# LayerNorm mean rebuilt: residual tiles summed on the Vector engine, then an fp32 matmul, in place of sixteen hi/lo matmuls

A Trainium2 kernel in raw Bass, reviewed for correctness before it was run.

## The reference

~~~python
import math
import jax
import jax.numpy as jnp
from jax import lax
import numpy as np
D_MODEL = 1024
BATCH = 1
SEQ = 512
DEPTH = 2
N_HEADS = 4
HEAD_DIM = D_MODEL // N_HEADS
BLOCK = 128
D_FF = 2816
N_EXPERTS = 8
TOP_K = 2
D_FF_EXPERT = D_FF // 4
PLE_DIM = 256
N_A = DEPTH // 2
N_B = DEPTH - N_A
N_DENSE = (DEPTH + 1) // 2
N_MOE = DEPTH // 2
DEEPNORM_ALPHA = (2.0 * DEPTH) ** 0.25
DEEPNORM_BETA = (8.0 * DEPTH) ** -0.25
FORGET_BIAS_INIT = 2.0
LN_EPS = 1e-5
kernel_name = "yoco_stickbreak_fox_moe_deepnorm"
def layer_norm(x, g, b):
    xf = x.astype(jnp.float32)
    mu = jnp.mean(xf, axis=-1, keepdims=True)
    var = jnp.mean(jnp.square(xf - mu), axis=-1, keepdims=True)
    y = (xf - mu) * lax.rsqrt(var + LN_EPS) * g.astype(jnp.float32) + b.astype(jnp.float32)
    return y.astype(x.dtype)
def split_heads(t):
    b, s, _ = t.shape
    return t.reshape(b, s, N_HEADS, HEAD_DIM).transpose(0, 2, 1, 3)
def merge_heads(o):
    b, h, s, dh = o.shape
    return o.transpose(0, 2, 1, 3).reshape(b, s, h * dh)
def stick_breaking_attention(q, k, v):
    b, h, s_len, _ = q.shape
    nb = s_len // BLOCK
    scale = 1.0 / math.sqrt(HEAD_DIM)
    r = jnp.arange(BLOCK)
    tri_in = (r[:, None] > r[None, :]).astype(jnp.float32)
    outs = []
    for bi in range(nb):
        lo, hi = bi * BLOCK, (bi + 1) * BLOCK
        nk = bi + 1
        z = jnp.einsum('bhqd,bhkd->bhqk', q[:, :, lo:hi], k[:, :, :hi]).astype(jnp.float32) * scale
        mask = jnp.arange(hi)[None, :] < (lo + r)[:, None]
        log_1m = jnp.where(mask, -jax.nn.softplus(z), 0.0)
        lb = log_1m.reshape(b, h, BLOCK, nk, BLOCK)
        tail_in = jnp.einsum('bhqnj,js->bhqns', lb, tri_in)
        rb = jnp.arange(nk)
        tri_x = (rb[:, None] > rb[None, :]).astype(jnp.float32)
        tail_x = jnp.einsum('bhqm,mn->bhqn', jnp.sum(lb, axis=-1), tri_x)
        tail = (tail_in + tail_x[..., None]).reshape(b, h, BLOCK, hi)
        a = jnp.where(mask, jnp.exp(jax.nn.log_sigmoid(z) + tail), 0.0)
        outs.append(jnp.einsum('bhqk,bhkd->bhqd', a.astype(v.dtype), v[:, :, :hi]))
    return merge_heads(jnp.concatenate(outs, axis=2))
def forgetting_attention(q, k, v, c):
    s_len = q.shape[2]
    nb = s_len // BLOCK
    scale = 1.0 / math.sqrt(HEAD_DIM)
    r = jnp.arange(BLOCK)
    outs = []
    for bi in range(nb):
        lo, hi = bi * BLOCK, (bi + 1) * BLOCK
        z = jnp.einsum('bhqd,bhkd->bhqk', q[:, :, lo:hi], k[:, :, :hi]).astype(jnp.float32) * scale
        z = z + c[:, :, lo:hi, None] - c[:, :, None, :hi]
        mask = jnp.arange(hi)[None, :] <= (lo + r)[:, None]
        w = jax.nn.softmax(jnp.where(mask, z, -jnp.inf), axis=-1)
        outs.append(jnp.einsum('bhqk,bhkd->bhqd', w.astype(v.dtype), v[:, :, :hi]))
    return merge_heads(jnp.concatenate(outs, axis=2))
def swiglu(x, w_gu, w_down):
    g, u = jnp.split(x @ w_gu, 2, axis=-1)
    return (jax.nn.silu(g) * u) @ w_down
def moe_swiglu(x, w_router, w_gu, w_down):
    logits = jnp.einsum('bsd,de->bse', x, w_router).astype(jnp.float32)
    top_val, top_idx = lax.top_k(logits, TOP_K)
    gates = jax.nn.softmax(top_val, axis=-1)
    gate_full = jnp.einsum('bsk,bske->bse', gates,
                           jax.nn.one_hot(top_idx, N_EXPERTS, dtype=jnp.float32))
    gate_full = gate_full.astype(x.dtype)
    out = jnp.zeros_like(x)
    for e in range(N_EXPERTS):
        out = out + gate_full[..., e:e + 1] * swiglu(x, w_gu[e], w_down[e])
    return out
def setup_inputs(seed: int = 0) -> dict:
    key = jax.random.key(seed)
    ks = jax.random.split(key, 20)
    d = D_MODEL
    f32 = jnp.float32
    sd = d ** -0.5
    beta = DEEPNORM_BETA
    nrm = lambda k, shape: jax.random.normal(k, shape, f32)
    x = nrm(ks[0], (BATCH, SEQ, d))
    p = nrm(ks[1], (DEPTH, BATCH, SEQ, PLE_DIM))
    qkv_col_scale = jnp.concatenate([jnp.ones((2 * d,), f32), jnp.full((d,), beta, f32)])
    a_w_qkv = nrm(ks[2], (N_A, d, 3 * d)) * sd * qkv_col_scale
    a_w_o = nrm(ks[3], (N_A, d, d)) * sd * beta
    kvf_col_scale = jnp.concatenate([jnp.ones((d,), f32), jnp.full((d,), beta, f32),
                                     jnp.ones((N_HEADS,), f32)])
    kvf_w = nrm(ks[4], (d, 2 * d + N_HEADS)) * sd * kvf_col_scale
    kvf_b_f = FORGET_BIAS_INIT + 0.1 * nrm(ks[5], (N_HEADS,))
    b_w_q = nrm(ks[6], (N_B, d, d)) * sd
    b_w_o = nrm(ks[7], (N_B, d, d)) * sd * beta
    ffn_w_gu = nrm(ks[8], (N_DENSE, d, 2 * D_FF)) * sd
    ffn_w_down = nrm(ks[9], (N_DENSE, D_FF, d)) * (D_FF ** -0.5) * beta
    moe_w_router = nrm(ks[10], (N_MOE, d, N_EXPERTS)) * sd
    moe_w_gu = nrm(ks[11], (N_MOE, N_EXPERTS, d, 2 * D_FF_EXPERT)) * sd
    moe_w_down = nrm(ks[12], (N_MOE, N_EXPERTS, D_FF_EXPERT, d)) * (D_FF_EXPERT ** -0.5) * beta
    ple_w_proj = nrm(ks[13], (DEPTH, PLE_DIM, d)) * (PLE_DIM ** -0.5) * beta
    ple_w_gate = nrm(ks[14], (DEPTH, d, d)) * sd
    ln_g = 1.0 + 0.02 * nrm(ks[15], (DEPTH, 2, d))
    ln_b = 0.02 * nrm(ks[16], (DEPTH, 2, d))
    return {"x": x, "p": p, "a_w_qkv": a_w_qkv, "a_w_o": a_w_o,
            "kvf_w": kvf_w, "kvf_b_f": kvf_b_f, "b_w_q": b_w_q, "b_w_o": b_w_o,
            "ffn_w_gu": ffn_w_gu, "ffn_w_down": ffn_w_down,
            "moe_w_router": moe_w_router, "moe_w_gu": moe_w_gu, "moe_w_down": moe_w_down,
            "ple_w_proj": ple_w_proj, "ple_w_gate": ple_w_gate,
            "ln_g": ln_g, "ln_b": ln_b}
def reference(x, p, a_w_qkv, a_w_o, kvf_w, kvf_b_f, b_w_q, b_w_o,
              ffn_w_gu, ffn_w_down, moe_w_router, moe_w_gu, moe_w_down,
              ple_w_proj, ple_w_gate, ln_g, ln_b):
    d = D_MODEL
    k_sh = v_sh = c_sh = None
    for i in range(DEPTH):
        if i < N_A:
            q, k, v = jnp.split(x @ a_w_qkv[i], 3, axis=-1)
            mix = stick_breaking_attention(split_heads(q), split_heads(k), split_heads(v))
            mix = mix @ a_w_o[i]
        else:
            if i == N_A:
                kvf = x @ kvf_w
                k_sh = split_heads(kvf[..., :d])
                v_sh = split_heads(kvf[..., d:2 * d])
                log_f = jax.nn.log_sigmoid(kvf[..., 2 * d:].astype(jnp.float32)
                                           + kvf_b_f.astype(jnp.float32))
                c_sh = jnp.cumsum(log_f.transpose(0, 2, 1), axis=-1)
            j = i - N_A
            q = split_heads(x @ b_w_q[j])
            mix = forgetting_attention(q, k_sh, v_sh, c_sh) @ b_w_o[j]
        x = layer_norm(DEEPNORM_ALPHA * x + mix, ln_g[i, 0], ln_b[i, 0])
        if i % 2 == 0:
            ff = swiglu(x, ffn_w_gu[i // 2], ffn_w_down[i // 2])
        else:
            ff = moe_swiglu(x, moe_w_router[i // 2], moe_w_gu[i // 2], moe_w_down[i // 2])
        x = layer_norm(DEEPNORM_ALPHA * x + ff, ln_g[i, 1], ln_b[i, 1])
        x = x + (p[i] @ ple_w_proj[i]) * jax.nn.sigmoid(x @ ple_w_gate[i])
    return x
_drawn_inputs = setup_inputs
def setup_inputs(seed=0):
    import zlib
    import numpy as np
    out = dict(_drawn_inputs(seed))
    spreads = {}
    factors = {'kvf_b_f': 64.0}
    for name, (base, spread) in spreads.items():
        noise = np.random.default_rng([zlib.crc32(name.encode()), seed]).standard_normal(out[name].shape)
        drawn = base * np.exp(spread * noise) if base else spread * noise
        out[name] = jnp.asarray(drawn.astype(out[name].dtype))
    for name, factor in factors.items():
        out[name] = (out[name] * factor).astype(out[name].dtype)
    return out
~~~

## The kernel before

This version passed the check below.

Parts that the change does not touch are left out, as marked.

~~~python
from contextlib import ExitStack
import concourse.bass as bass
from concourse import mybir
F32 = mybir.dt.float32
R32 = mybir.dt.float32r
U32 = mybir.dt.uint32
I32 = mybir.dt.int32
ACT = mybir.ActivationFunctionType
ALU = mybir.AluOpType
AX = mybir.AxisListType
P = 128
SEQ = 512
D = 1024
KD = D // P
TT = SEQ // P
H = 4
DH = D // H
DT = DH // P
FF = 2816
KF = FF // P
NE = 8
FE = 704
FC = (3 * P, FE - 3 * P)
KE = -(-FE // P)
FE_LAST = FE - (KE - 1) * P
PD = 256
KP = PD // P
DEPTH = 2
ALPHA = (2.0 * DEPTH) ** 0.25
SCALE = 1.0 / float(DH) ** 0.5
EPS = 1e-5
NEG = -1e30
BIG = 3e38
RAW = 4
SPLIT = 2
DEEP = 4
CH = 1536
WID = [SEQ - n * P for n in range(TT)]
OFF = [sum(WID[:n]) for n in range(TT)]
TRI = sum(WID)
PHASES = [
# ... lines 42 to 46 left out
BASE, SIZE, COUNT, NEXT_SIZE = {}, {}, {}, {}
# ... lines 48 to 52 left out
CHUNKS = _at
assert all(b % RAW == 0 for b in BASE.values())
PROJ_BANKS = [(0, 2, 6, 4), (0, 2, 0, 2)]
SLOT_TILES = (NE + 1) * TT
def by_tiles(eng, count, body):
    with eng.If(count < 2):
        body(1)
    with eng.Else():
        with eng.If(count < 3):
            body(2)
        with eng.Else():
            body(4)
def experts(nc, eng):
    return nc.Fori(0, NE, engines=[eng.engine], hint_back_edge=True, head_slot={eng.engine: 0})
L0 = BASE["moe"]
SLOTS = 6
# ... lines 69 to 82 left out
OUT_HI, _n = {}, 0
for _name in ("q0", "k0", "gu", "q1", "k1"):
    OUT_HI[_name] = _n
    _n += COUNT[_name]
EARLY = ("q0", "o0", "gu", "gate0", "q1", "o1")
VALUES = ("v0", "v1")
LAG = 3
GATED = {"gu": 0, "gate0": KF, "gate1": KF + KD}
def ahead_of(name, j, q):
    if name in EARLY and isinstance(q, int) and RAW * q + j < BASE[name] + 2:
        return [j + 2] if j == 0 else []
    return [j + 1]
def quads(eng, name, step, peel=False):
    first, rounds = BASE[name] // RAW, COUNT[name] // RAW
    start = 1 if name in EARLY else 0
    end = rounds - 1 if peel else rounds
    def straight(i0, i1):
        for i in range(i0, i1):
            for j in range(RAW):
                step(first + i, i, j, i == rounds - 1 and j == RAW - 1)
    if end - start > 2:
        straight(0, start)
        with eng.Fori(start, end) as i:
            for j in range(RAW):
                step(first + i, i, j, False)
        straight(end, rounds)
    else:
        straight(0, rounds)
def build(nc, x, p, a_w_qkv, a_w_o, kvf_w, kvf_b_f, b_w_q, b_w_o, ffn_w_gu, ffn_w_down,
          moe_w_router, moe_w_gu, moe_w_down, ple_w_proj, ple_w_gate, ln_g, ln_b, out):
    with ExitStack() as ctx:
        base = (nc.sbuf_base + 63) // 64 * 64
        place = [base]
# ... lines 116 to 124 left out
        def sem(name):
            return ctx.enter_context(nc.semaphore(name))
        x_exact = sb("x_exact", [P, KD, SEQ])
        work0 = place[0]
        x_hi = sb("x_hi", [P, KD, SEQ], R32)
        x_lo = sb("x_lo", [P, KD, SEQ], R32)
        raw = [sb(f"raw{i}", [P, CH]) for i in range(RAW)]
        w_hi = [sb(f"w_hi{i}", [P, CH], R32) for i in range(SPLIT)]
        w_lo = [sb(f"w_lo{i}", [P, CH], R32) for i in range(SPLIT)]
        ring = raw + [at(f"ring{i}", [P, CH], F32, base + 6 * i * 1024) for i in range(SLOTS - RAW)]
        ident = sb("ident", [P, P])
        ones = sb("ones", [P, P])
        mean_f = sb("mean_f", [P, P])
        mean_r = sb("mean_r", [P, P], R32)
        neg_ones = sb("neg_ones", [P, P], R32)
        neg_incl = sb("neg_incl", [P, P], R32)
        cum = sb("cum", [P, P])
        keep = sb("keep", [P, P])
        floor_a = sb("floor_a", [P, P])
        clip_b = sb("clip_b", [P, P])
        ln_rows = sb("ln_rows", [64, P])
        ln_cols = sb("ln_cols", [P, 64])
        w_f = sb("w_f", [P, KD, H])
        w_r = sb("w_r", [P, KD, NE])
        b_f = sb("b_f", [P, H])
        zb = at("zb", [P, TRI], F32, place[0])
        ln_a = at("ln_a", [P, TRI], F32, place[0])
        sp_wide = at("sp_wide", [P, SEQ], F32, place[0] + 4 * TRI)
        g_row = at("g_row", [P, D], F32, place[0])
        p_tok = sb("p_tok", [P, TT, PD])
        f_row = at("f_row", [H, SEQ], F32, place[0])
        b_row = at("b_row", [P, D], F32, place[0])
        h_tmp = [sb(f"h_tmp{i}", [P, SEQ]) for i in range(2)]
        eps = sb("eps", [P, 1])
        head_rows = sb("head_rows", [P, H])
        f_abs = sb("f_abs", [P, TT, H])
        f_pre = sb("f_pre", [P, TT, H])
        neg_max = sb("neg_max", [P, TT])
        row_sum = sb("row_sum", [P, TT])
        row_inv = sb("row_inv", [P, TT])
        logits = sb("logits", [P, TT, NE])
        top = sb("top", [P, TT, NE])
        top_at = sb("top_at", [P, TT, NE], U32)
        top_f = sb("top_f", [P, TT, 2])
        g_diff = sb("g_diff", [P, TT])
        g_exp = sb("g_exp", [P, TT])
# ... lines 171 to 183 left out
        G = (place[0] + 63) // 64 * 64
        KB = 1024
# ... lines 186 to 248 left out
        WB = [(m + 1) * P for m in range(TT)]
        OB = [sum(WB[:m]) for m in range(TT)]
        bank = [ctx.enter_context(nc.psum_tensor(f"bank{i}", [P, 512], F32)) for i in range(8)]
        x_dram = nc.dram_tensor("x_dram", (SEQ, D), F32, kind="Internal").ap()
        y_dram = nc.dram_tensor("y_dram", (2 * SEQ + P, D), F32, kind="Internal").ap()
# ... lines 254 to 262 left out
        chunk_done = sem("chunk_done")
        drained = sem("drained")
        out_hi = sem("out_hi")
        gated = sem("gated")
        hidden = sem("hidden")
        built = sem("built")
        consts = sem("consts")
        turned = sem("turned")
        turned_out = sem("turned_out")
        turned_hi = sem("turned_hi")
        turned_lo = sem("turned_lo")
        summed = sem("summed")
        y_hi_ready = sem("y_hi_ready")
        mean_done = sem("mean_done")
        centred = sem("centred")
        squared = sem("squared")
        var_done = sem("var_done")
        std_ready = sem("std_ready")
        rstd_ready = sem("rstd_ready")
        normed = sem("normed")
        shifted = sem("shifted")
        affine = sem("affine")
        x_ready = sem("x_ready")
        embedded = sem("embedded")
        proj_out = sem("proj_out")
# ... lines 288 to 377 left out
        BUILT = 8
        CONSTS = 2
        block = ctx.enter_context(nc.Block())
        @block.sync
        def _(sp_eng):
            def slot_free(q, j):
                sp_eng.wait_ge(lo_ready, 4 * q + j - RAW + 1)
            def from_cols(w, col0, k=KD, n=P):
                def step(q, i, j, last):
                    if not isinstance(q, int) or q > 0:
                        slot_free(q, j)
# ... lines 389 to 399 left out
            def v_step(w, col0):
                wv = w.rearrange("(g k p) n -> g p k n", p=P, g=2)
                def step(q, i, j, last):
                    slot_free(q, j)
                    sp_eng.dma_start(flat(j, 4, 256), wv[j % 2][:, :, bass.ds(col0 + (2 * i + j // 2) * 256, 256)]
# ... lines 405 to 496 left out
        def _(pool):
# ... lines 498 to 516 left out
            pool.iota(place_f[:, :, :], pattern=[[SEQ, 2], [P, TT]], base=0, channel_multiplier=1,
                      allow_small_or_imprecise_dtypes=True).then_inc(built, 1)
            pool.wait_ge(mix_lo, 2 * KD)
            pool.iota(lane_ids[:, :], pattern=[[1, P]], base=0, channel_multiplier=0,
                      allow_small_or_imprecise_dtypes=True).then_inc(built, 1)
            pool.iota(tile_ids[:, :], pattern=[[1, SLOT_TILES]], base=0, channel_multiplier=0,
                      allow_small_or_imprecise_dtypes=True).then_inc(built, 1)
            pool.iota(spare[:, :], pattern=[[0, 1]], base=2 * SEQ, channel_multiplier=1,
                      allow_small_or_imprecise_dtypes=True).then_inc(built, 1)
            pool.wait_ge(list_ready, 1)
            pool.wait_ge(rows_stored, 16)
# ... lines 528 to 557 left out
        def _(pe):
# ... lines 559 to 568 left out
            def free_of(value):
                if not isinstance(value, int) or value > 0:
                    pe.wait_ge(drained, value)
            def tiles(name, m_hi, m_lo, ahead=0, slots=SPLIT, arriving=None, between={}, mixed_before=None):
                def step(q, i, j, last):
                    if arriving is not None and isinstance(i, int) and i == 0 and j < 2:
                        if j:
# ... lines 576 to 615 left out
                weights(BASE[VALUES[l]] // RAW + c // RAW, c % RAW)
                if c % 2 == 0 and (l or c):
                    pe.wait_ge(v_ready, 2 * H * l + 2 * (c // 2))
                for t in range(TT):
                    for k in range(4):
                        w, kk = slice(k * 256, (k + 1) * 256), c % 2 * 4 + k
                        mm = mm3(bank[4 + t // 2][:, t % 2 * 256:(t % 2 + 1) * 256], x_hi[:, kk, t * P:(t + 1) * P],
                                 x_lo[:, kk, t * P:(t + 1) * P], w_hi[c % 2][:, w], w_lo[c % 2][:, w],
                                 kk == 0 and t % 2 == 0, kk == KD - 1)
                    if t == 1 and c % 2:
                        mm.then_inc(v_half, 1)
                mm.then_inc(chunk_done, 1)
            def mean(n, k):
                name, per = (("o0", 1), ("down", 2), ("o1", 1))[n]
                pe.wait_ge(drained, DRAINED[name] + per * (k + 1))
                pe.matmul(bank[4][:, :], mean_r[:, :], x_hi[:, k, :], start=k == 0, stop=False)
                mm = pe.matmul(bank[4][:, :], mean_r[:, :], x_lo[:, k, :], start=False, stop=k == KD - 1)
                if k == KD - 1:
                    mm.then_inc(mean_done, 1)
            def variance(n):
                for k in range(KD):
                    pe.wait_ge(squared, KD * n + k + 1)
                    pe.matmul(bank[5][:, :], mean_f[:, :], sq[k % 2][:, :], start=k == 0, stop=k == KD - 1
                              ).then_inc(var_done, 1)
            def turn_p(layer):
                pe.wait_ge(p_loaded, 16 * (layer + 1))
                for k in range(KP):
                    for t in range(TT):
                        mm = pe.transpose(bank[6 + k][:, t * P:(t + 1) * P], p_tok[:, t, k * P:(k + 1) * P], ident[:, :])
                    mm.then_inc(turned, 1)
            def embed(layer):
                pe.wait_ge(turned_lo, KD + KP * (layer + 1))
                name = f"proj{layer}"
                def step(q, i, j, last):
                    weights(q, j)
                    free_of(DRAINED[name] + (0 if layer == 0 else max(0, j - 1)))
# ... lines 652 to 683 left out
            def scores_a(h):
                for g, n in enumerate(reversed(range(TT))):
                    if h:
                        pe.wait_ge(a_ready, TT * (h - 1) + g + 1)
                    else:
                        pe.wait_ge(drained, DRAINED["k0"] + 4 + g + 1)
                        pe.wait_ge(masks, 1)
                    for d in range(DT):
# ... lines 692 to 694 left out
                    pe.matmul(bank[g][:, 0:P], turn_r[:, :], mask_r[:, :], start=False, stop=True,
                              skip_group_check=True).then_inc(z_done, 1)
            def sp_part(h, n, i):
                return narrow[h][i][:, OFF[n] - SEQ:OFF[n] - SEQ + WID[n]] if n else wide[h][i][:, :]
# ... lines 699 to 721 left out
                        mm = mm3(bank[6 + d][:, n * P:], v_hi[:, n, c], v_lo[:, n, c], sp_part(h, n, 0), sp_part(h, n, 1),
                                 n == 0, n == TT - 1)
                mm.then_inc(mixed, DT)
            scores_a(0)
            for h in range(H):
                value_chunk(0, 2 * h)
                tails_a(h)
                value_chunk(0, 2 * h + 1)
                if h + 1 < H:
                    scores_a(h + 1)
                mix_a(h)
            tiles("o0", q_hi, q_lo, mixed_before=0)
            for k in range(KD):
                mean(0, k)
            variance(0)
            tiles("gu", x_hi, x_lo, arriving=0)
            def down_step(q, i, j, last):
                weights(q, j)
                if j % 2 == 0:
                    free_of(DRAINED["down"] + 4 * i + j - 2)
                for k in range(KF // 2):
                    w, kk = slice(k * P, (k + 1) * P), j % 2 * (KF // 2) + k
                    mm = mm3(bank[j // 2][:, :], w_hi[j % 2][:, w], w_lo[j % 2][:, w], h_hi[:, kk, :], h_lo[:, kk, :],
                             kk == 0, kk == KF - 1)
                mm.then_inc(chunk_done, 1)
            pe.wait_ge(drained, DRAINED["down"])
            quads(pe, "down", down_step)
            turn_p(0)
            for k in range(KD):
                mean(1, k)
            variance(1)
            embed(0)
            tiles("gate0", x_hi, x_lo, arriving=KD)
            tiles("q1", x_hi, x_lo, arriving=2 * KD)
            pe.wait_ge(small_loaded, 48)
            pe.wait_ge(embedded, KD)
            for k in range(KD):
                mm = pe.matmul(bank[4][0:H, :], w_f[:, k, :], x_exact[:, k, :], start=k == 0, stop=k == KD - 1)
            mm.then_inc(f_done, 1)
            def turn_f():
                pe.wait_ge(f_step, 1)
                for t in range(TT):
# ... lines 764 to 773 left out
            def scores_b(h):
                pe.wait_ge(sides_ready, h + 1)
                for m in range(TT):
                    if h:
                        pe.wait_ge(wt_ready, TT * (h - 1) + m + 1)
                    else:
                        pe.wait_ge(drained, DRAINED["k1"] + 4 + m + 1)
                    for d in range(DT):
                        f = DT * h + d
# ... lines 783 to 786 left out
                    pe.matmul(bank[m][:, m * P:WB[m]], turn_r[:, :], mask_r[:, :],
                              start=False, stop=True, skip_group_check=True).then_inc(z2_done, 1)
            def turn_b(h):
                for m in range(TT):
# ... lines 791 to 803 left out
                        mm = mm3(bank[6 + d][:, n * P:], v_hi[:, n, c], v_lo[:, n, c], wt[:, n, DT * h, n * P:],
                                 wt[:, n, DT * h + 1, n * P:], n == 0, n == TT - 1)
                mm.then_inc(mixed, DT)
            scores_b(0)
            for h in range(H):
                value_chunk(1, 2 * h)
                turn_b(h)
                value_chunk(1, 2 * h + 1)
                if h + 1 < H:
                    scores_b(h + 1)
                mix_b(h)
            tiles("o1", q_hi, q_lo, mixed_before=KD)
            for k in range(KD):
                mean(2, k)
            variance(2)
            for k in range(KD):
                pe.wait_ge(affine, 2 * KD + k + 1)
                mm = pe.matmul(bank[5][0:NE, :], w_r[:, k, :], x_exact[:, k, :], start=k == 0, stop=k == KD - 1)
            mm.then_inc(router_done, 1)
            def turn_rows(t):
                if t >= 2:
                    pe.wait_ge(rows_copied, t - 1)
                for k in range(KD):
                    mm = pe.transpose(bank[t % 2 * 2 + k // 4][:, k % 4 * P:(k % 4 + 1) * P],
                                      x_exact[:, k, t * P:(t + 1) * P], ident[:, :])
                mm.then_inc(rows_turned, 1)
# ... lines 830 to 856 left out
            pe.wait_ge(tiles_ready, 1)
            pe.wait_ge(drained, DRAINED["turn"])
            def count(e):
                return pe.value_load(tiles_i[0:1, bass.ds(e, 1)], min_val=1, max_val=TT)
# ... lines 861 to 868 left out
            def turn_x(e, count_e):
                def body(n):
                    pe.wait_ge(first_turned, e + 1)
                    pe.nop().then_inc(xg_turned, share(0, n))
                    for t in range(1, n):
                        if t >= 2:
# ... lines 875 to 980 left out
        def _(act):
            def split_hi(q, j, n, last64=None):
# ... lines 983 to 985 left out
                if last64 is None:
                    act.copy(w_hi[j % 2][:, 0:n], raw[j][:, 0:n]).then_inc(hi_ready, 1)
                else:
                    act.wait_ge(last_loaded[j // 2], last64)
                    act.copy(w_hi[j % 2][:, 0:1024], raw[j][:, 0:1024])
                    act.copy(w_hi[j % 2][0:FE_LAST, 1024:1536], raw[j][0:FE_LAST, 1024:1536]).then_inc(hi_ready, 1)
            def second_early(name):
                split_hi(BASE[name] // RAW, 1, SIZE[name])
# ... lines 994 to 997 left out
            def deep_ahead(q, i, j):
                if 4 * i + j + DEEP - 1 < COUNT["gate1"]:
                    c = 4 * q + j + DEEP - 1
                    act.wait_ge(raw_loaded[c % RAW], 16 * (c // RAW + 1))
                    act.wait_ge(chunk_done, c + 1 - DEEP)
                    act.copy(w_hi[c % DEEP][:, 0:SIZE["gate1"]], raw[c % RAW][:, 0:SIZE["gate1"]]).then_inc(hi_ready, 1)
            def tiles_hi(name, dst, scale=1.0, between={}):
                def step(q, i, j, last):
                    ahead(name, q, j, last)
                    act.wait_ge(chunk_done, 4 * q + j + 1)
# ... lines 1008 to 1010 left out
                quads(act, name, step, peel=True)
            def split_value(l, c):
                c += BASE[VALUES[l]]
                split_hi(c // RAW, c % RAW, KD * P)
            def value_hi(l, g):
                for b in range(2):
                    if b:
                        act.wait_ge(chunk_done, BASE[VALUES[l]] + 2 * g + 2)
                    else:
                        act.wait_ge(v_half, H * l + g + 1)
                    act.copy(v_hi[:, 2 * b:2 * b + 2, g * 256:(g + 1) * 256],
                             bank[4 + b][:, :].rearrange("p (t n) -> p t n", t=2)).then_inc(v_hi_ready, 1)
            def sum_hi(n, k):
                act.wait_ge(summed, KD * n + k + 1)
                act.copy(x_hi[:, k, :], x_exact[:, k, :]).then_inc(y_hi_ready, 1)
            def residual_hi(name, n):
                def step(q, i, j, last):
                    ahead(name, q, j, last)
                    if name != "down":
                        sum_hi(n, 4 * i + j)
                    elif j % 2:
                        sum_hi(n, 2 * i + j // 2)
                quads(act, name, step, peel=True)
            def project_out(j):
                act.wait_ge(chunk_done, BASE["proj0"] + j + 1)
                for s in range(2):
                    op = act.copy(proj[:, 2 * j + s, :], bank[PROJ_BANKS[0][j] + s][:, :])
                op.then_inc(proj_out, 1)
            def affine_tile(n, k):
                g, b = ln_cols[:, n * KD + k:n * KD + k + 1], ln_cols[:, 32 + n * KD + k:33 + n * KD + k]
                act.wait_ge(normed, KD * n + k + 1)
                if n == 2:
                    act.activation(x_exact[:, k, :], x_exact[:, k, :], ACT.Identity, bias=b, scale=g).then_inc(affine, 1)
                else:
                    act.activation(x_hi[:, k, :], x_exact[:, k, :], ACT.Identity, bias=b).then_inc(shifted, 1)
            def shift_exact(k):
                act.activation(x_exact[:, k, :], x_exact[:, k, :], ACT.Identity,
                               bias=ln_cols[:, 32 + k:33 + k]).then_inc(affine, 1)
            def norm(n):
                if n == 1:
                    act.preload_act_table_set("natural_log_exp_and_others")
                for k in range(KD):
                    act.wait_ge(centred, KD * n + k + 1)
                    if k >= 2:
                        act.wait_ge(var_done, KD * n + k - 1)
                    act.activation(sq[k % 2][:, :], x_exact[:, k, :], ACT.Square).then_inc(squared, 1)
                q_proj = BASE["proj0"] // RAW
                if n == 0:
# ... lines 1059 to 1082 left out
            def turned_p(layer):
                for k in range(KP):
                    act.wait_ge(turned, KD + 1 + KP * layer + k + 1)
                    act.copy(pt_hi[layer][:, k, :], bank[6 + k][:, :]).then_inc(turned_hi, 1)
            def gate(layer, n):
                name = f"gate{layer}"
                def step(q, i, j, last):
                    if layer:
                        deep_ahead(q, i, j)
# ... lines 1092 to 1096 left out
                if layer == 0:
                    second_early("q1")
                    for k in range(KD):
                        act.wait_ge(embedded, k + 1)
                        act.copy(x_hi[:, k, :], x_exact[:, k, :]).then_inc(affine, 1)
            for k in range(KD):
                act.wait_ge(turned, k + 1)
                act.copy(x_hi[:, k, :], bank[4 + k % 4][:, :]).then_inc(turned_hi, 1)
                if k in (1, 3):
                    split_hi(0, k // 2, SIZE["q0"])
            tiles_hi("q0", q_hi, SCALE)
            tiles_hi("k0", k_hi)
            def mix_high(l, h):
                act.wait_ge(mixed, KD * l + DT * (h + 1))
                for d in range(DT):
                    act.copy(q_hi[:, DT * h + d, :], bank[6 + d][:, :]).then_inc(mix_hi, 1)
            act.preload_act_table_set("natural_log_exp_and_others")
            for h in range(H):
# ... lines 1115 to 1129 left out
                act.wait_ge(sp_ready, 2 * h + 1)
                act.copy(narrow[h][0][:, :], sp_narrow[h][:, :]).then_inc(sp_hi_ready, 1)
                act.wait_ge(sp_ready, 2 * h + 2)
                act.copy(wide[h][0][:, :], sp_wide[:, :]).then_inc(sp_hi_ready, 1)
                if h:
                    mix_high(0, h - 1)
# ... lines 1136 to 1144 left out
            def gu_step(q, i, j, last):
# ... lines 1146 to 1153 left out
                act.wait_ge(chunk_done, 4 * q + j + 1)
                act.activation(h_tmp[j // 2][:, :], bank[j - 1][:, :], ACT.Silu).then_inc(gated, 1)
                act.wait_ge(hidden, m + 1)
                act.copy(h_hi[:, m, :], h_tmp[j // 2][:, :]).then_inc(out_hi, 2)
            quads(act, "gu", gu_step, peel=True)
            residual_hi("down", 1)
# ... lines 1160 to 1176 left out
            def turned_b(h, m):
                act.wait_ge(w_turned, TT * h + m + 1)
                src = bank[m][:, 0:WB[m]].rearrange("p (n t) -> p n t", t=P)
                act.copy(wt[:, 0:m + 1, DT * h, m * P:(m + 1) * P], src).then_inc(wt_hi_ready, 1)
            for h in range(H):
                if h:
# ... lines 1183 to 1196 left out
            for t in range(TT):
                act.wait_ge(rows_turned, t + 1)
                act.copy(x_rows[:, t, 0:512], bank[t % 2 * 2][:, :])
                act.copy(x_rows[:, t, 512:1024], bank[t % 2 * 2 + 1][:, :]).then_inc(rows_copied, 1)
            act.wait_ge(rows_copied, TT)
            act.dma_start(x_dram.rearrange("(t p) d -> p t d", p=P), x_rows[:, :, :]).then_inc(rows_stored, 16)
# ... lines 1203 to 1265 left out
            deep_hi(0, 2)
            act.nop().then_inc(banks_out, 8)
            act.preload_act_table_set("silu_and_others")
            with experts(nc, act) as e:
# ... lines 1270 to 1273 left out
            def gate_high(c):
# ... lines 1275 to 1278 left out
                else:
                    act.wait_ge(xg_ready, TT * NE + TT)
                act.copy(gate_hi[c][:, 0:n], raw[j][:, 0:n]).then_inc(hi_ready, 1)
            def spread(t):
                act.wait_ge(centre_ready, t + 1)
# ... lines 1284 to 1320 left out
        def _(dve):
            def minus(dst, a, b):
                return dve.tensor_tensor(dst, a, b, ALU.subtract)
            def split_lo(q, j, n, last64=False):
                dve.wait_ge(hi_ready, 4 * q + j + 1)
                if last64:
# ... lines 1327 to 1329 left out
                else:
                    minus(w_lo[j % 2][:, 0:n], raw[j][:, 0:n], w_hi[j % 2][:, 0:n].bitcast(F32)).then_inc(lo_ready, 1)
            def second_early(name):
                split_lo(BASE[name] // RAW, 1, SIZE[name])
# ... lines 1334 to 1346 left out
            def tiles_lo(name, hi, lo, scale=1.0, between={}):
                def step(q, i, j, last):
                    ahead(name, q, j, last)
                    dve.wait_ge(out_hi, OUT_HI[name] + 4 * i + j + 1)
                    low(lo[:, 4 * i + j, :], bank[j][:, :], hi[:, 4 * i + j, :], scale).then_inc(drained, 1)
                    if isinstance(i, int) and 4 * i + j in between:
                        between[4 * i + j]()
# ... lines 1354 to 1357 left out
            def value_lo(l, g):
                c = slice(g * 256, (g + 1) * 256)
                for b in range(2):
                    dve.wait_ge(v_hi_ready, 2 * (H * l + g) + b + 1)
                    low(v_lo[:, 2 * b:2 * b + 2, c], bank[4 + b][:, :].rearrange("p (t n) -> p t n", t=2),
                        v_hi[:, 2 * b:2 * b + 2, c]).then_inc(v_ready, 1)
            def mask(cut):
                dve.tensor_copy(turn_r[:, :], ident[:, :])
                dve.tensor_copy(mask_r[:, :], cut[:, :]).then_inc(masks, 1)
            def sum_exact(k, psum):
                dve.scalar_tensor_tensor(out=x_exact[:, k, :], in0=x_exact[:, k, :], scalar=ALPHA, in1=psum,
                                         op0=ALU.mult, op1=ALU.add).then_inc(summed, 1)
            def sum_low(n, k):
                dve.wait_ge(y_hi_ready, KD * n + k + 1)
                return minus(x_lo[:, k, :], x_exact[:, k, :], x_hi[:, k, :].bitcast(F32))
            def add_residual(n, k, psum):
                sum_exact(k, psum)
                return sum_low(n, k)
            def residual(name, n):
                def step(q, i, j, last):
                    ahead(name, q, j, last)
                    if name != "down":
                        dve.wait_ge(chunk_done, 4 * q + j + 1)
                        add_residual(n, 4 * i + j, bank[j][:, :]).then_inc(drained, 1)
                    elif j % 2:
                        dve.wait_ge(chunk_done, 4 * q + j + 1)
                        dve.wait_ge(affine, KD)
                        add_residual(n, 2 * i + j // 2, bank[j // 2][:, :]).then_inc(drained, 2)
                quads(dve, name, step, peel=True)
            def norm(n):
                dve.wait_ge(mean_done, n + 1)
                for k in range(KD):
                    minus(x_exact[:, k, :], x_exact[:, k, :], bank[4][:, :]).then_inc(centred, 1)
                q_proj = BASE["proj0"] // RAW
                if n == 0:
                    second_early("gu")
                if n == 1:
                    ahead("proj0", q_proj, 0, False)
                dve.wait_ge(rstd_ready, n + 1)
                dve.wait_ge(squared, KD * (n + 1))
                def scale(k):
                    if n == 2:
                        dve.tensor_tensor(x_exact[:, k, :], x_exact[:, k, :], rstd[:, :], ALU.mult).then_inc(normed, 1)
                    else:
                        dve.scalar_tensor_tensor(out=x_exact[:, k, :], in0=x_exact[:, k, :],
# ... lines 1403 to 1426 left out
            def embed(layer):
                name = f"proj{layer}"
                def step(q, i, j, last):
                    ahead(name, q, j, last)
                    dve.wait_ge(chunk_done, 4 * q + j + 1)
                    for s in range(2):
                        op = dve.tensor_copy(proj_tok[:, 2 * s:2 * s + 2, j * 256:(j + 1) * 256],
                                             bank[j % 2 * 2 + s][:, :].rearrange("p (t n) -> p t n", t=2))
                    op.then_inc(drained, 1)
                quads(dve, name, step)
            def gate(layer):
                name = f"gate{layer}"
                def step(q, i, j, last):
                    if layer:
                        deep_ahead(q, i, j)
# ... lines 1442 to 1447 left out
                    dve.wait_ge(gated, GATED[name] + k + 1)
                    dve.tensor_tensor(proj[:, k, :], source, sig[:, k, :], ALU.mult).then_inc(drained, 1)
                    dve.wait_ge(drained, DRAINED[name] + k + 1)
                    dve.scalar_tensor_tensor(out=x_exact[:, k, :], in0=x_exact[:, k, :],
                                             scalar=ln_cols[:, 32 + KD + k:33 + KD + k], in1=proj[:, k, :],
                                             op0=ALU.add, op1=ALU.add).then_inc(embedded, 1)
                quads(dve, name, step)
                if layer == 0:
                    second_early("q1")
                    for k in range(KD):
                        dve.wait_ge(affine, KD + k + 1)
                        minus(x_lo[:, k, :], x_exact[:, k, :], x_hi[:, k, :].bitcast(F32)).then_inc(x_ready, 1)
            dve.wait_ge(built, BUILT)
            dve.memset(eps[:, :], EPS)
            dve.tensor_scalar(neg_ones[:, :], ones[:, :], -1.0, None, ALU.mult)
            dve.tensor_copy(mean_r[:, :], mean_f[:, :])
            dve.tensor_copy(neg_incl[:, :], neg_incl_f[:, :]).then_inc(consts, 1)
            for k in range(KD):
                dve.wait_ge(turned_hi, k + 1)
                low(x_lo[:, k, :], bank[4 + k % 4][:, :], x_hi[:, k, :]).then_inc(turned_lo, 1)
                if k == 3:
                    split_lo(0, 1, SIZE["q0"])
                dve.tensor_copy(x_exact[:, k, :], bank[4 + k % 4][:, :]).then_inc(turned_out, 1)
                if k == 0:
                    split_lo(0, 0, SIZE["q0"])
            def copy_ln():
                dve.wait_ge(turned, KD + 1)
                dve.tensor_copy(ln_cols[:, :], bank[4][:, 0:64]).then_inc(consts, 1)
# ... lines 1476 to 1483 left out
            for h in range(H):
# ... lines 1485 to 1494 left out
                for g, (part, full) in enumerate(((narrow[h], sp_narrow[h]), (wide[h], sp_wide))):
                    dve.wait_ge(sp_hi_ready, 2 * h + g + 1)
                    minus(part[1][:, :], full[:, :], part[0][:, :].bitcast(F32)).then_inc(sp_lo_ready, 1)
                if h:
                    mix_low(h - 1)
                for g, (part, lo, hi) in enumerate(((narrow[h], SEQ, TRI), (wide[h], 0, SEQ))):
# ... lines 1501 to 1504 left out
                    dve.wait_ge(a_hi_ready, 2 * h + g + 1)
                    minus(part[1][:, :], ln_a[:, lo:hi], part[0][:, :].bitcast(F32)).then_inc(a_lo_ready, 1)
                split_value(0, 2 * h + 2)
            value_lo(0, H - 1)
# ... lines 1509 to 1512 left out
            def gu_step(q, i, j, last):
# ... lines 1514 to 1519 left out
                dve.wait_ge(out_hi, OUT_HI["gu"] + 2 * (m + 1))
                minus(h_lo[:, m, :], t[:, :], h_hi[:, m, :].bitcast(F32)).then_inc(drained, 2)
            quads(dve, "gu", gu_step, peel=True)
            residual("down", 1)
# ... lines 1524 to 1529 left out
            def gate_sums():
# ... lines 1531 to 1538 left out
                for t in range(TT):
                    dve.tensor_copy(t_side[64:128, t * P:(t + 1) * P], ones[64:128, :])
                dve.nop().then_inc(side_step, 1)
                mask(clip_b)
            def gate_lows():
# ... lines 1544 to 1566 left out
            def max_b(h, m):
                dve.wait_ge(z2_done, TT * h + m + 1)
                dve.tensor_reduce(neg_max[:, m:m + 1], bank[m][:, 0:WB[m]], AX.X, ALU.max, negate=True).then_inc(max_ready, 1)
            def weights_b(h, m):
                s = TT * h + m
# ... lines 1572 to 1607 left out
            dve.wait_ge(route_step, 3)
            minus(g_diff[:, :], top[:, :, 1], top[:, :, 0]).then_inc(route_step, 1)
            for t in range(TT):
                op = dve.max_index(top_at[:, t, :], top[:, t, :], logits[:, t, :])
# ... lines 1612 to 1619 left out
            dve.wait_ge(route_step, 7)
            dve.tensor_tensor(sel_any[:, :, :], sel[:, 0, :, :], sel[:, 1, :, :], ALU.add).then_inc(route_step, 1)
            dve.wait_ge(ranked, 1)
            for t in range(TT):
# ... lines 1624 to 1626 left out
            for b in tiles_f:
                dve.memset(b[:, NE:], 1.0)
            dve.tensor_scalar(tiles_f[0][:, 0:NE], counts, float(P), 1.0, ALU.is_gt, ALU.add).then_inc(slot_step, 1)
            dve.wait_ge(slot_step, 2)
            for c in range(2):
                dve.tensor_tensor(sel[:, c, :, :], sel[:, c, :, :], slot_all[:, :, :], ALU.mult)
            dve.scalar_tensor_tensor(out=tiles_f[1][:, 0:NE], in0=counts, scalar=2.0 * P, in1=tiles_f[0][:, 0:NE],
                                     op0=ALU.is_gt, op1=ALU.add).then_inc(slot_step, 1)
            dve.wait_ge(slot_step, 3)
            for c in range(2):
                dve.tensor_reduce(slot_f[:, c, :], sel[:, c, :, :], AX.X, ALU.add)
            dve.scalar_tensor_tensor(out=tiles_f[0][:, 0:NE], in0=counts, scalar=3.0 * P, in1=tiles_f[1][:, 0:NE],
                                     op0=ALU.is_gt, op1=ALU.add).then_inc(slot_step, 1)
            dve.wait_ge(slot_step, 4)
            dve.tensor_copy(slot_i[:, :, :], slot_f[:, :, :]).then_inc(slots_ready, 1)
# ... lines 1642 to 1800 left out
_INS = ["x", "p", "a_w_qkv", "a_w_o", "kvf_w", "kvf_b_f", "b_w_q", "b_w_o", "ffn_w_gu", "ffn_w_down",
        "moe_w_router", "moe_w_gu", "moe_w_down", "ple_w_proj", "ple_w_gate", "ln_g", "ln_b"]
def kernel(**inputs):
# ... lines 1804 to 1808 left out
    for name in _INS:
        a = np.ascontiguousarray(inputs[name])
        arrays[name] = a
        args.append(nc.dram_tensor(name, a.shape, mybir.dt.from_np(a.dtype), kind="ExternalInput").ap())
    args.append(nc.dram_tensor("result", (1, SEQ, D), F32, kind="ExternalOutput").ap())
# ... lines 1814 to 1816 left out
~~~

## The change

The change shortens the path from the residual add to the LayerNorm mean. The Vector engine keeps a running fp32 sum of the first seven residual tiles in `y_sum`, which borrows `h_tmp[0]`. The Tensor engine then needs two fp32 matmuls with `mean_f` instead of sixteen float32r matmuls over `x_hi` and `x_lo`. The hi/lo splits of the residual, `mean_r` and `y_hi_ready` go away, and the Vector engine's `down` loop is unrolled so that the tile number is a Python integer.

~~~diff
--- before.py
+++ after.py
@@ -91,17 +91,17 @@
 def ahead_of(name, j, q):
     if name in EARLY and isinstance(q, int) and RAW * q + j < BASE[name] + 2:
         return [j + 2] if j == 0 else []
     return [j + 1]
-def quads(eng, name, step, peel=False):
+def quads(eng, name, step, peel=False, unrolled=False):
     first, rounds = BASE[name] // RAW, COUNT[name] // RAW
     start = 1 if name in EARLY else 0
     end = rounds - 1 if peel else rounds
     def straight(i0, i1):
         for i in range(i0, i1):
             for j in range(RAW):
                 step(first + i, i, j, i == rounds - 1 and j == RAW - 1)
-    if end - start > 2:
+    if end - start > 2 and not unrolled:
         straight(0, start)
         with eng.Fori(start, end) as i:
             for j in range(RAW):
                 step(first + i, i, j, False)
@@ -134,9 +134,8 @@
         ring = raw + [at(f"ring{i}", [P, CH], F32, base + 6 * i * 1024) for i in range(SLOTS - RAW)]
         ident = sb("ident", [P, P])
         ones = sb("ones", [P, P])
         mean_f = sb("mean_f", [P, P])
-        mean_r = sb("mean_r", [P, P], R32)
         neg_ones = sb("neg_ones", [P, P], R32)
         neg_incl = sb("neg_incl", [P, P], R32)
         cum = sb("cum", [P, P])
         keep = sb("keep", [P, P])
@@ -154,8 +153,9 @@
         p_tok = sb("p_tok", [P, TT, PD])
         f_row = at("f_row", [H, SEQ], F32, place[0])
         b_row = at("b_row", [P, D], F32, place[0])
         h_tmp = [sb(f"h_tmp{i}", [P, SEQ]) for i in range(2)]
+        y_sum = h_tmp[0]
         eps = sb("eps", [P, 1])
         head_rows = sb("head_rows", [P, H])
         f_abs = sb("f_abs", [P, TT, H])
         f_pre = sb("f_pre", [P, TT, H])
@@ -271,9 +271,9 @@
         turned_out = sem("turned_out")
         turned_hi = sem("turned_hi")
         turned_lo = sem("turned_lo")
         summed = sem("summed")
-        y_hi_ready = sem("y_hi_ready")
+        gathered = sem("gathered")
         mean_done = sem("mean_done")
         centred = sem("centred")
         squared = sem("squared")
         var_done = sem("var_done")
@@ -624,15 +624,15 @@
                                  kk == 0 and t % 2 == 0, kk == KD - 1)
                     if t == 1 and c % 2:
                         mm.then_inc(v_half, 1)
                 mm.then_inc(chunk_done, 1)
-            def mean(n, k):
-                name, per = (("o0", 1), ("down", 2), ("o1", 1))[n]
-                pe.wait_ge(drained, DRAINED[name] + per * (k + 1))
-                pe.matmul(bank[4][:, :], mean_r[:, :], x_hi[:, k, :], start=k == 0, stop=False)
-                mm = pe.matmul(bank[4][:, :], mean_r[:, :], x_lo[:, k, :], start=False, stop=k == KD - 1)
-                if k == KD - 1:
-                    mm.then_inc(mean_done, 1)
+            def mean(n):
+                name = ("o0", "down", "o1")[n]
+                pe.wait_ge(drained, DRAINED[name] + COUNT[name] - COUNT[name] // KD)
+                pe.wait_ge(gathered, (KD - 2) * (n + 1))
+                pe.matmul(bank[4][:, :], mean_f[:, :], y_sum[:, :], start=True, stop=False)
+                pe.wait_ge(summed, KD * (n + 1))
+                pe.matmul(bank[4][:, :], mean_f[:, :], x_exact[:, KD - 1, :], start=False, stop=True).then_inc(mean_done, 1)
             def variance(n):
                 for k in range(KD):
                     pe.wait_ge(squared, KD * n + k + 1)
                     pe.matmul(bank[5][:, :], mean_f[:, :], sq[k % 2][:, :], start=k == 0, stop=k == KD - 1
@@ -730,10 +730,9 @@
                 if h + 1 < H:
                     scores_a(h + 1)
                 mix_a(h)
             tiles("o0", q_hi, q_lo, mixed_before=0)
-            for k in range(KD):
-                mean(0, k)
+            mean(0)
             variance(0)
             tiles("gu", x_hi, x_lo, arriving=0)
             def down_step(q, i, j, last):
                 weights(q, j)
@@ -746,10 +745,9 @@
                 mm.then_inc(chunk_done, 1)
             pe.wait_ge(drained, DRAINED["down"])
             quads(pe, "down", down_step)
             turn_p(0)
-            for k in range(KD):
-                mean(1, k)
+            mean(1)
             variance(1)
             embed(0)
             tiles("gate0", x_hi, x_lo, arriving=KD)
             tiles("q1", x_hi, x_lo, arriving=2 * KD)
@@ -812,10 +810,9 @@
                 if h + 1 < H:
                     scores_b(h + 1)
                 mix_b(h)
             tiles("o1", q_hi, q_lo, mixed_before=KD)
-            for k in range(KD):
-                mean(2, k)
+            mean(2)
             variance(2)
             for k in range(KD):
                 pe.wait_ge(affine, 2 * KD + k + 1)
                 mm = pe.matmul(bank[5][0:NE, :], w_r[:, k, :], x_exact[:, k, :], start=k == 0, stop=k == KD - 1)
@@ -1019,18 +1016,11 @@
                     else:
                         act.wait_ge(v_half, H * l + g + 1)
                     act.copy(v_hi[:, 2 * b:2 * b + 2, g * 256:(g + 1) * 256],
                              bank[4 + b][:, :].rearrange("p (t n) -> p t n", t=2)).then_inc(v_hi_ready, 1)
-            def sum_hi(n, k):
-                act.wait_ge(summed, KD * n + k + 1)
-                act.copy(x_hi[:, k, :], x_exact[:, k, :]).then_inc(y_hi_ready, 1)
             def residual_hi(name, n):
                 def step(q, i, j, last):
                     ahead(name, q, j, last)
-                    if name != "down":
-                        sum_hi(n, 4 * i + j)
-                    elif j % 2:
-                        sum_hi(n, 2 * i + j // 2)
                 quads(act, name, step, peel=True)
             def project_out(j):
                 act.wait_ge(chunk_done, BASE["proj0"] + j + 1)
                 for s in range(2):
@@ -1366,14 +1356,17 @@
                 dve.tensor_copy(mask_r[:, :], cut[:, :]).then_inc(masks, 1)
             def sum_exact(k, psum):
                 dve.scalar_tensor_tensor(out=x_exact[:, k, :], in0=x_exact[:, k, :], scalar=ALPHA, in1=psum,
                                          op0=ALU.mult, op1=ALU.add).then_inc(summed, 1)
-            def sum_low(n, k):
-                dve.wait_ge(y_hi_ready, KD * n + k + 1)
-                return minus(x_lo[:, k, :], x_exact[:, k, :], x_hi[:, k, :].bitcast(F32))
             def add_residual(n, k, psum):
                 sum_exact(k, psum)
-                return sum_low(n, k)
+                if 0 < k < KD - 1:
+                    dve.wait_ge(summed, KD * n + k + 1)
+                    if k > 1:
+                        dve.wait_ge(gathered, (KD - 2) * n + k - 1)
+                    before = x_exact[:, 0, :] if k == 1 else y_sum[:, :]
+                    dve.tensor_tensor(y_sum[:, :], before, x_exact[:, k, :], ALU.add).then_inc(gathered, 1)
+                return dve.nop()
             def residual(name, n):
                 def step(q, i, j, last):
                     ahead(name, q, j, last)
                     if name != "down":
@@ -1382,9 +1375,9 @@
                     elif j % 2:
                         dve.wait_ge(chunk_done, 4 * q + j + 1)
                         dve.wait_ge(affine, KD)
                         add_residual(n, 2 * i + j // 2, bank[j // 2][:, :]).then_inc(drained, 2)
-                quads(dve, name, step, peel=True)
+                quads(dve, name, step, peel=True, unrolled=True)
             def norm(n):
                 dve.wait_ge(mean_done, n + 1)
                 for k in range(KD):
                     minus(x_exact[:, k, :], x_exact[:, k, :], bank[4][:, :]).then_inc(centred, 1)
@@ -1459,9 +1452,8 @@
                         minus(x_lo[:, k, :], x_exact[:, k, :], x_hi[:, k, :].bitcast(F32)).then_inc(x_ready, 1)
             dve.wait_ge(built, BUILT)
             dve.memset(eps[:, :], EPS)
             dve.tensor_scalar(neg_ones[:, :], ones[:, :], -1.0, None, ALU.mult)
-            dve.tensor_copy(mean_r[:, :], mean_f[:, :])
             dve.tensor_copy(neg_incl[:, :], neg_incl_f[:, :]).then_inc(consts, 1)
             for k in range(KD):
                 dve.wait_ge(turned_hi, k + 1)
                 low(x_lo[:, k, :], bank[4 + k % 4][:, :], x_hi[:, k, :]).then_inc(turned_lo, 1)
~~~

## The check

The check is the build for the chip, then a run in the instruction-level simulator with its race detector on. The run must end, and the outputs must be finite and agree with the reference within bounds. The ways it can end:

A. it passes
B. a data race: two accesses to the same memory (SBUF, PSUM or DRAM) that nothing orders, a PSUM bank conflict among them
C. a semaphore race: a wait that different increments can meet, or an increment or clear that is not ordered with a wait and can change what the wait sees
D. deadlock or hang: instructions wait on each other for ever, whether the build finds the cycle, the simulator stops, or the run times out
E. NaN or inf turns up in an output or on the way
F. wrong values: finite, but they differ from the reference by more than the check allows
G. a read of memory that was never written or still holds another tile's data, or an access out of bounds
H. the build refuses the kernel: no space, an operand or instruction that the hardware rules do not allow, or a check of the builder such as low-precision accumulation
I. the chip stops the program with an error

## The review, before the run

**`drained` from `dve.nop()`.** This is the riskiest new idiom. `add_residual` now returns `dve.nop()`, which carries the `drained` increment. The Trainium skill's PSUM page says a nop's increment is no completion signal for earlier engine work. For k = 1..6 the nop follows `dve.wait_ge(summed, KD * n + k + 1)`, so the PSUM read is finished. For k = 0 and k = 7 nothing waits before the nop.

- k = 0 in o0/o1: bank 0 is next written by tile 4. Its weights need the `split_lo` of chunk 4, issued in step 3, after the wait on `summed` for k = 2. Ordered.
- k = 0 in `down`: tile 2 reuses bank 0 under `free_of(DRAINED["down"] + 4 * i + j - 2)`, which is D+2 and is met by the bare nop. The same tile calls `weights(q, j)` for chunk 4. Its `split_lo` runs on the Vector engine after `sum_exact(0)`, and `lo_ready` rises when it completes. The kernel already relies on in-order completion, for example for `neg_ones`, whose write carries no increment of its own. Ordered.
- k = 7: `mean` waits `summed >= KD * (n + 1)`, raised by the sum itself, before PE writes any later bank. Ordered.
- Nop and engine increments of `drained` cannot swap. Before each residual, PE has waited for the previous phase's total and DVE has waited on PE.

**Counts.**
- `gathered`: k = 1..6 gives 6 = KD-2 per norm. The in-loop wait 6n+k-1 names exactly the previous addition.
- `summed`: 8 per norm.
- `drained`: PE waits D+7 for o0/o1 (8-1) and D+14 for `down` (16-2), the totals after k = 6. The totals per phase stay 8 and 16.
- `mean_done`: one per norm. `consts` still reaches 2.
- No new wait depends on `mean`, so no cycle appears.

**Unrolling.** `down` has 16 chunks and 4 rounds, so it was the residual phase that used `Fori`. `straight` passes the same q, i, j, and `last` only at the end. `down` is not in `EARLY`, so `ahead_of` still gives `[j + 1]`. o0 and o1 were already straight. The other engines keep their own loops.

**`y_sum`.**
- RAW is covered by `gathered` and `summed`. The PE read is covered by `gathered >= 6(n+1)`.
- The next overwrite follows `mean_done`. SiLU writes into `h_tmp[0]` follow gu's `chunk_done`, after `mean(0)` on PE. Before `down`, the last `h_tmp[0]` readers are covered by `out_hi` and the `drained`/`chunk_done` chain.

**Overlays.** If `sb` packs tightly, `h_tmp[0]` lies at bytes 4096..6144 from the start of `p_tok`.
- It meets the tail of `zb`/`ln_a` (0..5120) and the head of `sp_wide` (5120..7168). Their ACT readers are waited for through `sp_hi_ready` and `a_ready`, before o0.
- It meets `f_row`, which is used before attention B's scores.
- It meets `b_row`, whose DMA is not shown. The n = 2 sum is a new late use of this space. A load issued before o1's mean finished would collide. `b_row` pairs with `g_row`, which covers `p_tok`. `turn_p(1)` is not in the shown code around o1, so a load after it most likely falls after `mean(2)`. This place deserves the least trust.

**`x_exact`.** Centring in place follows `mean_done`, which follows both PE matmuls and every addition.

**`bank[4]`.** It has one group of two matmuls, start then stop, with nothing between. Earlier readers precede the awaited Vector instructions.

**Removed waits.** ACT no longer waits `summed` in the residual. Its weight splits keep their own chunk pacing, and `norm` still waits `centred`. After the norms that follow o0 and `down`, `x_hi` and `x_lo` are rewritten before PE uses them. In o1 the router uses `x_exact`.

**Numerics.** x0..x6 plus x7 covers all 1024 features. `mean_f` already served the variance as fp32. The result should match the split product closely.

**Build.** Space shrinks by 512 bytes per partition. A leftover hidden use of `mean_r` or `y_hi_ready` would be a build error, but none is visible.

Chances: A 79%, B 8%, C 3%, D 2%, E 1%, F 3%, G 1%, H 2%, I 1%.

Forecast: A

## The result

The version passed the check. It also gave the right result on a Trainium2 chip.

## An earlier try

An earlier version of this change failed with a data race:

~~~text
RaceCondition: Single-core race (core 0)
READ(h_tmp0_83) without proper synchronization with prior op WRITE(h_tmp0_83) which is DVE instruction #514, but this READ is only synchronized with DVE instructions through #513.
Prior Instruction I-8938 : DVE TensorTensor wait:S[gathered]>=17 out=[dt.float32@h_tmp0_83_set:[[512, 128], [1, 512]]] in=[dt.float32@h_tmp0_83_set:[[512, 128], [1, 512]], dt.float32@x_exact_49_set+3072:[[4096, 128], [1, 512]]] op=AluOpType.add  update:S[gathered]++1
Current Instruction I-4441 :  PE Matmult wait:S[gathered]>=18 out=[dt.float32@bank4_set:[[512, 128], [1, 512]]] in=[dt.float32@h_tmp0_83_set:[[512, 128], [1, 512]], dt.float32@mean_f_64_set:[[128, 128], [1, 128]]] start_tensor_calc=True stop_tensor_calc=False tile_size=(128, 128) tile_position=(0, 0) 
~~~

From that version to this one:

~~~diff
--- before.py
+++ after.py
@@ -86,27 +86,27 @@
     _n += COUNT[_name]
 EARLY = ("q0", "o0", "gu", "gate0", "q1", "o1")
 VALUES = ("v0", "v1")
 LAG = 3
 GATED = {"gu": 0, "gate0": KF, "gate1": KF + KD}
 def ahead_of(name, j, q):
     if name in EARLY and isinstance(q, int) and RAW * q + j < BASE[name] + 2:
         return [j + 2] if j == 0 else []
     return [j + 1]
-def quads(eng, name, step, peel=False):
+def quads(eng, name, step, peel=False, unrolled=False):
     first, rounds = BASE[name] // RAW, COUNT[name] // RAW
     start = 1 if name in EARLY else 0
     end = rounds - 1 if peel else rounds
     def straight(i0, i1):
         for i in range(i0, i1):
             for j in range(RAW):
                 step(first + i, i, j, i == rounds - 1 and j == RAW - 1)
-    if end - start > 2:
+    if end - start > 2 and not unrolled:
         straight(0, start)
         with eng.Fori(start, end) as i:
             for j in range(RAW):
                 step(first + i, i, j, False)
         straight(end, rounds)
     else:
         straight(0, rounds)
 def build(nc, x, p, a_w_qkv, a_w_o, kvf_w, kvf_b_f, b_w_q, b_w_o, ffn_w_gu, ffn_w_down,
           moe_w_router, moe_w_gu, moe_w_down, ple_w_proj, ple_w_gate, ln_g, ln_b, out):
@@ -1353,36 +1353,36 @@
                         v_hi[:, 2 * b:2 * b + 2, c]).then_inc(v_ready, 1)
             def mask(cut):
                 dve.tensor_copy(turn_r[:, :], ident[:, :])
                 dve.tensor_copy(mask_r[:, :], cut[:, :]).then_inc(masks, 1)
             def sum_exact(k, psum):
                 dve.scalar_tensor_tensor(out=x_exact[:, k, :], in0=x_exact[:, k, :], scalar=ALPHA, in1=psum,
                                          op0=ALU.mult, op1=ALU.add).then_inc(summed, 1)
             def add_residual(n, k, psum):
                 sum_exact(k, psum)
-                if not isinstance(k, int) or 0 < k < KD - 1:
+                if 0 < k < KD - 1:
                     dve.wait_ge(summed, KD * n + k + 1)
-                    if not isinstance(k, int) or k > 1:
+                    if k > 1:
                         dve.wait_ge(gathered, (KD - 2) * n + k - 1)
-                    before = x_exact[:, 0, :] if isinstance(k, int) and k == 1 else y_sum[:, :]
+                    before = x_exact[:, 0, :] if k == 1 else y_sum[:, :]
                     dve.tensor_tensor(y_sum[:, :], before, x_exact[:, k, :], ALU.add).then_inc(gathered, 1)
                 return dve.nop()
             def residual(name, n):
                 def step(q, i, j, last):
                     ahead(name, q, j, last)
                     if name != "down":
                         dve.wait_ge(chunk_done, 4 * q + j + 1)
                         add_residual(n, 4 * i + j, bank[j][:, :]).then_inc(drained, 1)
                     elif j % 2:
                         dve.wait_ge(chunk_done, 4 * q + j + 1)
                         dve.wait_ge(affine, KD)
                         add_residual(n, 2 * i + j // 2, bank[j // 2][:, :]).then_inc(drained, 2)
-                quads(dve, name, step, peel=True)
+                quads(dve, name, step, peel=True, unrolled=True)
             def norm(n):
                 dve.wait_ge(mean_done, n + 1)
                 for k in range(KD):
                     minus(x_exact[:, k, :], x_exact[:, k, :], bank[4][:, :]).then_inc(centred, 1)
                 q_proj = BASE["proj0"] // RAW
                 if n == 0:
                     second_early("gu")
                 if n == 1:
                     ahead("proj0", q_proj, 0, False)
~~~

## Why

The earlier try decides the most delicate place, the count of `gathered`. There, `down` still ran through `Fori`. It is not in `EARLY`, so `start` is 0; its 16 chunks give 4 rounds and `peel` makes `end` 3. Since 3 > 2, rounds 0 to 2 were traced once with a loop value `i`, and the tile number `2 * i + j // 2` was not a Python integer.

The old guard `if not isinstance(k, int) or 0 < k < KD - 1` was therefore true for every tile in the loop, k = 0 included. The loop added six times (k = 0..5) and the peeled round once (k = 6). That is seven increments where `mean` counts on `KD - 2` = 6. The totals became 6 after n = 0, 13 after n = 1 and 19 after n = 2.

The message matches. The unordered write waits `S[gathered]>=17`, which is 6 * 2 + 6 - 1, and reads `x_exact` at offset 3072 = 6 * 512. So it is k = 6 of n = 2, and it raises the 19th increment. PE waits for 18, which the k = 5 addition already meets.

The fault made in norm 1 was thus reported at norm 2. A likely reason is that in `down` the k = 6 addition stands in the step of chunk 13, ahead of the Vector engine's split of chunk 15, whose `lo_ready` PE awaits. In `o1` the split of the last chunk comes before the k = 6 addition. Part of that pacing is in lines left out.

The old code also took `y_sum` as `before` at k = 0 and k = 1 of `down`. The sum would have started from whatever `h_tmp[0]` held after `gu`. That gives a wrong mean even without the race; not run.

With `unrolled=True`, k is an integer everywhere. Each norm adds at k = 1..6, starts from `x_exact[:, 0, :]`, and raises `gathered` by exactly 6. `pe.wait_ge(gathered, (KD - 2) * (n + 1))` then names the last addition, and `x_exact[:, KD - 1, :]` enters through the second matmul after `summed`.

The second risk is `return dve.nop()`, which carries `drained`. The Trainium skill's PSUM page says a nop's increment does not signal that earlier engine work is complete. The earlier try agrees: PE also waited `drained`, raised by the nop after k = 6, yet was ordered only through instruction #513, not the addition #514. So `drained` does not protect `y_sum`; `gathered` does.

For the PSUM banks, k = 1..6 have `dve.wait_ge(summed, KD * n + k + 1)` in front of the nop. For k = 0 and k = 7 the order comes from other semaphores. Tile 2 of `down` needs a weight split that follows `sum_exact(0)` on the Vector engine, and the k = 7 sum is covered by `summed` before the second mean matmul.

Reuse of `h_tmp[0]` closes through `mean_done`: the `gu` writes and the next norm's sums come after PE has read `y_sum`.

The pass does not show each of these orders singly. The overlay with `b_row` and the exact pacing rest partly on lines left out. Whether the nop after k = 0 or k = 7 would be safe without the other semaphores was not run.

## On a chip

The version gave the right result on a Trainium2 chip, which alone does not show that every order holds. The Trainium skill's PSUM page says a nop's increment can fire while earlier engine work is in flight, and that two engines in one bank and quadrant at once raise an error. The order after k = 0 and k = 7 therefore rests on the other semaphores in the code, and how many chip runs were made is not shown.

## The review in hindsight

The forecast was right. The deciding step was the count "`gathered`: k = 1..6 gives 6 = KD-2 per norm", with the check that the in-loop wait names the previous addition. That is the count the earlier try got wrong.

The review treated unrolling separately, as a matter of "same q, i, j", and did not say that the count depends on it. With a loop value for k, the guard cannot drop k = 0 or pick `x_exact[:, 0, :]` as the start. The integer k is what makes 6 true for `down`, and this was the line to tie to the count.

Its distrust of `dve.nop()` was sound. It correctly looked for a completion signal other than `drained` for each tile.

One sentence is too broad. For k = 7 it says `mean` waits on `summed` "before PE writes any later bank". The first mean matmul writes `bank[4]`, and `turn_p(0)` writes banks 6 and 7, before that wait. This does no harm, because the k = 7 sum reads `bank[1]` in `down` and `bank[3]` in `o0` and `o1`.

## What to carry to other kernels

When a loop body branches in Python on the trip number, check whether that number is an integer or a loop value at trace time. A branch that falls to its general case for every trip can add an increment and skip an initial value. An extra increment stays in a cumulative semaphore, so count totals across all phases; here the slip in norm 1 was reported at norm 2. Where a nop carries a semaphore, look for a completion increment on the instruction whose access matters, and check that the other engine's order really goes through a wait on it or on later work that follows it.
